# A change to a kernel

A Trainium2 kernel in Tile. Each change is traced through the code before it is run; then its result is given, and at the end why.

## The inputs

From the reference program:

~~~python
D_MODEL = 1024
BATCH = 1
SEQ = 2048
DEPTH = 1
CHUNK = 64
D_MIX = D_MODEL
D_A = D_MIX // 2
D_B = D_MIX - D_A
A_HEADS = 4
A_BLOCK = 128
A_HEAD_DIM = D_A // A_HEADS
B_HEADS = 4
B_DK = D_B // 2
B_DV = D_B
B_HEAD_K = B_DK // B_HEADS
B_HEAD_V = B_DV // B_HEADS
B_GATE_RANK = 16
B_GATE_TAU = 16.0
D_FF = 4 * D_MODEL
D_IN = 2 * D_A + 2 * B_DK + 2 * B_DV + B_GATE_RANK
EPS = 1e-6
kernel_name = "hybrid_gmlp_gla_sqrelu_sandwich"
_drawn_inputs = setup_inputs
def setup_inputs(seed: int = 0) -> dict:
    key = jax.random.key(seed)
    ks = jax.random.split(key, 20)
    n = jax.random.normal
    def gain(k, d):
        return 1.0 + 0.05 * n(k, (DEPTH, d), jnp.float32)
    return {
        "x": n(ks[0], (BATCH, SEQ, D_MODEL), jnp.float32),
        "pre_mix_g": gain(ks[1], D_MODEL),
        "w_in": n(ks[2], (DEPTH, D_MODEL, D_IN), jnp.float32) * D_MODEL ** -0.5,
        "gmlp_ln_g": gain(ks[3], D_A),
        "gmlp_ln_b": 0.02 * n(ks[4], (DEPTH, D_A), jnp.float32),
        "gmlp_ws": n(ks[5], (DEPTH, A_HEADS, A_BLOCK, A_BLOCK), jnp.float32) * A_BLOCK ** -0.5,
        "gmlp_bs": 1.0 + 0.1 * n(ks[6], (DEPTH, A_HEADS, A_BLOCK), jnp.float32),
        "gmlp_out_g": gain(ks[7], D_A),
        "gla_gate_w": n(ks[8], (DEPTH, B_GATE_RANK, B_DK), jnp.float32) * B_GATE_RANK ** -0.5,
        "gla_gate_b": 0.5 * n(ks[9], (DEPTH, B_DK), jnp.float32),
        "gla_out_g": gain(ks[10], B_DV),
        "w_out": n(ks[11], (DEPTH, D_MIX, D_MODEL), jnp.float32) * D_MIX ** -0.5,
        "post_mix_g": gain(ks[12], D_MODEL),
        "pre_ff_g": gain(ks[13], D_MODEL),
        "w_ff1": n(ks[14], (DEPTH, D_MODEL, D_FF), jnp.float32) * D_MODEL ** -0.5,
        "w_ff2": n(ks[15], (DEPTH, D_FF, D_MODEL), jnp.float32) * D_FF ** -0.5,
        "post_ff_g": gain(ks[16], D_MODEL),
    }
def setup_inputs(seed=0):
    import zlib
    import numpy as np
    out = dict(_drawn_inputs(seed))
    spreads = {}
    factors = {'gmlp_ln_g': 10.357,
     'gmlp_ln_b': 25.083,
     'gla_out_g': 2.869,
     'gmlp_bs': 3.854,
     'gmlp_out_g': 2.971}
    for name, (base, spread) in spreads.items():
        noise = np.random.default_rng([zlib.crc32(name.encode()), seed]).standard_normal(out[name].shape)
        drawn = base * np.exp(spread * noise) if base else spread * noise
        out[name] = __import__('jax').numpy.asarray(drawn.astype(out[name].dtype))
    for name, factor in factors.items():
        out[name] = (out[name] * factor).astype(out[name].dtype)
    return out
~~~

## The kernel

This version passes the check below. Parts that the changes do not touch are left out, as marked.

~~~python
from contextlib import ExitStack
import numpy as np
import concourse.bass as bass
import concourse.tile as tile
from concourse import mybir
from concourse._compat import with_exitstack
F32 = mybir.dt.float32
F32R = mybir.dt.float32r
U32 = mybir.dt.uint32
AF = mybir.ActivationFunctionType
ALU = mybir.AluOpType
PSUM = bass.MemoryType.PSUM
DRAM = bass.MemoryType.DRAM
P = 128
D = 1024
S = 2048
KT = D // P
DFF = 4 * D
EPS = 1e-6
TB = 512
NB = S // TB
TPB = TB // P
# ... lines 23 to 36 stand in the diff
    "k": [(1280, 256)],
    "g": [(2048, 512)],
    "v": [(512, 512)],
    "u": [(0, 512)],
}
class Jobs:
    def __init__(self):
        self.queue = []
        self.active = []
        self.now = 0
    def add(self, *jobs):
        self.queue.extend(jobs)
    def step(self):
        for j, (fn, most) in enumerate(self.queue):
            if len(self.active) >= 4:
                break
            if sum(x[0] == most for x in self.active) < most:
                self.active.append([most, fn(), 0])
                self.queue.pop(j)
                break
        for x in self.active:
            if x[2] <= self.now:
                wait = next(x[1], None)
                if wait is None:
                    self.active.remove(x)
                else:
                    x[2] = self.now + wait
                return True
        return False
    def tick(self, steps=1):
        self.now += 1
        for _ in range(steps):
            self.step()
    def drain(self):
        while self.queue or self.active:
            if not self.step():
                self.now += 1
@with_exitstack
def trunk(
    ctx: ExitStack, tc, x, xt, pre_mix_g, w_in, ln_g, ln_b, wst, bst, out_g, gate_w, gate_b,
    w_out, post_mix_g, pre_ff_g, w1, w2, post_ff_g, tri, sel, mask, ident_in, out,
):
    nc = tc.nc
    v, a, pe, pool, dma = nc.vector, nc.scalar, nc.tensor, nc.gpsimd, nc.sync
    ctx.enter_context(tc.manual_schedule(engines={mybir.EngineType.PE}))
    cst = ctx.enter_context(tc.tile_pool(name="cst", bufs=1))
# ... lines 83 to 94 stand in the diff
    dma.dma_start(gpre, pre_mix_g)
    ident = cst.tile([P, P], F32, name="ident")
    outg = cst.tile([P, KT], F32, name="outg")
    fgt = cst.tile([P, KT], F32, name="fgt")
    def slot(name, dt=F32, tag="big"):
        return big.tile([P, 512], dt, name=name, tag=tag, bufs=4 if tag == "four" else NBIG)
    def split_lo(out_lo, src, hi):
        v.tensor_tensor(out_lo, src, hi.bitcast(F32), ALU.subtract)
    def mm3(ps, ahi, alo, bhi, blo, start, stop):
        pe.matmul(ps, ahi, blo, start=start, stop=False)
        pe.matmul(ps, ahi, bhi, start=False, stop=False)
        pe.matmul(ps, alo, bhi, start=False, stop=stop)
    def bank(name, tag="mx"):
        return ps.tile([P, 512], F32, name=name, tag=tag)
    def rsqrt(small, ss, n, scale, name):
        r = small.tile([P, n], F32, name=f"rs_{name}", tag="rs", bufs=6)
        v.tensor_scalar(r, ss, scale, EPS, ALU.mult, ALU.add)
        pool.tensor_tensor(r, r, mhalf[:, :n], ALU.pow)
        return r
    lng = mix.tile([P, 512], F32, name="lng")
    lnb = mix.tile([P, 512], F32, name="lnb")
    gw = mix.tile([16, 256], F32, name="gw")
    gb = mix.tile([P, 256], F32, name="gb")
    wt = mix.tile([P, 512], F32, name="wt")
    bs = mix.tile([P, 4], F32, name="bs")
    msk = mix.tile([P, P], U32, name="msk")
    trif = mix.tile([P, 260], F32, name="trif")
    trir = mix.tile([P, 260], F32R, name="trir")
    stm = [mix.tile([P, 512], F32, name=f"stm{i}") for i in range(2)]
    qtm = [mix.tile([P, 512], F32, name=f"qtm{i}") for i in range(2)]
    pg = wp.tile([P, D], F32, name="pg", tag="pg")
    def consts():
        dma.dma_start(ident, ident_in)
        dma.dma_start(gw, gate_w)
        dma.dma_start(gb, gate_b.partition_broadcast(P))
        dma.dma_start(msk, mask)
        dma.dma_start(trif[:, 0:256], tri)
        dma.dma_start(trif[:, 256:258], sel)
        dma.dma_start(lng, ln_g.partition_broadcast(P))
        dma.dma_start(lnb, ln_b.partition_broadcast(P))
        dma.dma_start(wt, wst)
        dma.dma_start(bs, bst)
        dma.dma_start(outg, out_g)
        dma.dma_start(fgt, pre_ff_g)
        dma.dma_start(pg, post_mix_g.partition_broadcast(P))
        v.tensor_copy(trir[:, 0:258], trif[:, 0:258])
        v.memset(wt.rearrange("p (h i) -> p h i", h=4)[64:P, :, 0:64], 0.0)
        for s in stm + qtm:
            v.memset(s, 0.0)
    def stage(name):
        return wp.tile([P, 512], F32, name=name, tag="ws", bufs=NS)
    loads = {}
    def load_y(b, k):
        xs = stage(f"xt_{b}_{k}")
        dma.dma_start(xs, xt[k * P:(k + 1) * P, b * TB:(b + 1) * TB])
        hi, lo = slot(f"yh_{b}_{k}", F32R), slot(f"yl_{b}_{k}", F32R)
        a.activation(hi, xs, AF.Copy, scale=gpre[:, k:k + 1])
        v.scalar_tensor_tensor(lo, xs, gpre[:, k:k + 1], hi.bitcast(F32), ALU.mult, ALU.subtract)
        return hi, lo
    def load_w(name, src, cols, k, gain=None):
        st = stage(f"ws_{name}_{k}")
        at = 0
        for c0, c in cols:
# ... lines 158 to 165 stand in the diff
            split_lo(lo, st, hi)
        else:
            a.activation(hi, st, AF.Copy, scale=gain)
            v.scalar_tensor_tensor(lo, st, gain, hi.bitcast(F32), ALU.mult, ALU.subtract)
        return hi, lo
    def product(name, ks, lhs, rhs, evac, steps=1, before=None):
        pss = None
        for k in ks:
            if before:
                before(k)
            wh, wl = rhs(k)
            lh = [lhs(k, t) for t in range(TPB)]
            if pss is None:
                pss = [bank(f"pp_{name}_{t}", "mm") for t in range(TPB)]
            for t in range(TPB):
                mm3(pss[t][:, :wh.shape[-1]], *lh[t], wh, wl, k == ks[0], k == ks[-1])
            if k == ks[-1]:
                for t in range(TPB):
                    evac(t, pss[t][:, :wh.shape[-1]])
            jobs.tick(steps)
    def stats_x(b):
        ss = mix.tile([P, 2, TPB], F32, name=f"ssx{b}", tag="ssx", bufs=2)
        for t in range(TPB):
            for hf in range(2):
                xr = stage(f"xr_{b}_{t}_{hf}")
                i = b * TPB + t
                dma.dma_start(xr, x[i * P:(i + 1) * P, hf * 512:(hf + 1) * 512])
                a.activation(xr, xr, AF.Square, accum_out=ss[:, hf, t:t + 1])
                if (t, hf) != (TPB - 1, 1):
                    yield
        s1, s2 = ss[:, 0, :], ss[:, 1, :]
        v.tensor_tensor(s1, s1, s2, ALU.add)
        r = mix.tile([P, TPB], F32, name=f"rx{b}", tag="rx", bufs=2)
        v.tensor_scalar(r, s1, 1.0 / D, EPS, ALU.mult, ALU.add)
        pool.tensor_tensor(r, r, mhalf[:, :TPB], ALU.pow)
        rx[b] = r
    jobs = Jobs()
    rx = {}
    ys = {}
    z = {}
    ab = {}
    state = None
    def put(i, src, part):
        pt = bank(f"pt{i}_{part}")
        for k in range(4):
            pe.transpose(pt[:, k * P:(k + 1) * P], src[:, k * P:(k + 1) * P], ident)
        hi, lo = slot(f"abh{i}_{part}", F32R), slot(f"abl{i}_{part}", F32R)
        a.copy(hi, pt)
        split_lo(lo, pt, hi)
        ab[i, part] = (hi, lo)
    table = None
    def lookup(out_, in_, func, **kw):
        nonlocal table
        both = func in (AF.Exp, AF.Ln)
        pre = None
        if both and table != "ln":
            pre = tc.keep_in_program_order(a.preload_act_table_set("natural_log_exp_and_others"))
        r = a.activation(out_, in_, func, **kw)
        if pre is not None:
            tc.keep_in_program_order(r)
        if func != AF.Copy:
            table = "ln" if both else func
    def gla(i):
        nonlocal state
        qlr, kk, vb, sg = z.pop(("q", i)), z.pop(("k", i)), z.pop(("vb", i)), z.pop(("g", i))
        p0 = bank(f"lt{i}")
        pe.transpose(p0[0:16, 0:P], qlr[:, 256:272], ident)
        lrt = mix.tile([16, P], F32, name=f"lrt{i}", tag="lrt", bufs=2)
        v.tensor_copy(lrt, p0[0:16, 0:P])
        yield 1
        p1 = bank(f"gt{i}")
        pe.matmul(p1[:, 0:256], lrt, gw, start=True, stop=True)
        xs = mix.tile([P, 256], F32, name=f"xs{i}", tag="xs", bufs=2)
        v.tensor_tensor(xs, p1[:, 0:256], gb, ALU.add)
        e = mix.tile([P, 256], F32, name=f"e{i}", tag="e", bufs=2)
        a.activation(e, xs, AF.Abs)
        lookup(e, e, AF.Exp, scale=-1.0)
        lookup(e, e, AF.Ln, bias=1.0)
        v.scalar_tensor_tensor(xs, xs, 0.0, e, ALU.min, ALU.subtract)
        lah = mix.tile([P, 256], F32R, name=f"lah{i}", tag="lah", bufs=2)
        lal = mix.tile([P, 256], F32R, name=f"lal{i}", tag="lal", bufs=2)
        v.tensor_copy(lah, xs)
        split_lo(lal, xs, lah)
        yield 3
        p2 = bank(f"cm{i}")
        for n, m in ((0, 0), (256, P)):
            pe.matmul(p2[:, n:n + 256], trir[:, m:m + P], lal, start=True, stop=False)
            pe.matmul(p2[:, n:n + 256], trir[:, m:m + P], lah, start=False, stop=True)
        p3 = bank(f"dc{i}")
        for hf in range(2):
            sl = slice(hf * P, (hf + 1) * P)
            pe.matmul(p3[:, 2 * hf:2 * hf + 2], lal[:, sl], trir[:, 256:258], start=True, stop=False)
            pe.matmul(p3[:, 2 * hf:2 * hf + 2], lah[:, sl], trir[:, 256:258], start=False, stop=True)
# ... lines 259 to 262 left out
        lookup(e1, p2[:, 0:256], AF.Exp)
        lookup(e2, p2[:, 0:256], AF.Exp, scale=-1.0)
        lookup(e3, p2[:, 256:512], AF.Exp)
# ... lines 266 to 269 left out
        v.scalar_tensor_tensor(qe, qlr[:, 0:256], 0.125, e1, ALU.mult, ALU.mult)
        v.tensor_tensor(ke, kk, e2, ALU.mult)
        pool.tensor_tensor(kd, kk, e3, ALU.mult)
        yield 2
        p4 = bank(f"qk{i}")
# ... lines 275 to 278 left out
        a.copy(kt, p4[:, 256:512])
# ... lines 280 to 282 left out
        a.copy(qv[0:64, :, 0, :], pv[0:64])
        v.tensor_copy(qv[64:P, :, 1, :], pv[64:P])
        yield 1
        p5 = bank(f"sc{i}")
        for hf in range(2):
            sl = slice(hf * 256, (hf + 1) * 256)
            pe.matmul(p5[:, sl], kt[:, hf * P:(hf + 1) * P], qt[:, sl], start=True, stop=True)
        sm = stm[i % 2]
        v.copy_predicated(
            sm.rearrange("p (h i) -> p h i", h=4), msk.unsqueeze(1).broadcast_to([P, 4, P]),
            p5.rearrange("p (h i) -> p h i", h=4),
        )
        before = state
        if before is not None:
            sp = mix.tile([P, 256], F32, name=f"sp{i}", tag="sp", bufs=2)
            for hf in range(2):
                v.tensor_scalar(sp[:, hf * P:(hf + 1) * P], before[:, hf * P:(hf + 1) * P],
                                dec[:, 2 * hf:2 * hf + 1], None, ALU.mult)
        if i < NT - 1:
            p7 = bank(f"up{i}")
# ... lines 303 to 306 left out
            state = mix.tile([P, 256], F32, name=f"st{i}", tag="st", bufs=2)
            for hf in range(2):
                sl = slice(hf * P, (hf + 1) * P)
                if before is None:
                    v.tensor_copy(state[:, sl], p7[:, sl])
                else:
                    v.scalar_tensor_tensor(state[:, sl], before[:, sl], dec[:, 2 * hf + 1:2 * hf + 2],
                                           p7[:, sl], ALU.mult, ALU.add)
        yield 2
        p6 = bank(f"o{i}")
        for h in range(4):
            hs, hf = slice(h * P, (h + 1) * P), h // 2
            pe.matmul(p6[:, hs], sm[:, hs], vb[:, hs], start=True, stop=before is None)
            if before is not None:
                pe.matmul(p6[:, hs], qt[:, hs], sp[:, hf * P:(hf + 1) * P], start=False, stop=True)
        ss = mix.tile([P, 4], F32, name=f"sso{i}", tag="sso", bufs=2)
        for h in range(4):
            a.activation(jk(i, h), p6[:, h * P:(h + 1) * P], AF.Square,
                         accum_out=ss[:, h:h + 1])
        r = rsqrt(mix, ss, 4, 1.0 / P, f"o{i}")
        for h in range(4):
            hs = slice(h * P, (h + 1) * P)
            v.scalar_tensor_tensor(sg[:, hs], p6[:, hs], r[:, h:h + 1], sg[:, hs], ALU.mult, ALU.mult)
        yield 2
        put(i, sg, 1)
    def jk(i, h):
        return mix.tile([P, P], F32, name=f"jo{i}_{h}", tag="jo", bufs=1)
    def spatial(i):
        vv = z["v", i]
        st = mix.tile([P, 6], F32, name=f"bn{i}", tag="bn", bufs=2)
        v.bn_stats(st, vv)
        mv = mix.tile([P, 2], F32, name=f"mv{i}", tag="mv", bufs=2)
        v.bn_aggr(mv, st)
        r = rsqrt(mix, mv[:, 1:2], 1, 1.0, f"v{i}")
        v.scalar_tensor_tensor(vv, vv, mv[:, 0:1], lng, ALU.subtract, ALU.mult)
        v.scalar_tensor_tensor(vv, vv, r, lnb, ALU.mult, ALU.add)
        yield 2
        p0 = bank(f"mixd{i}")
        for h in range(4):
            hs = slice(h * P, (h + 1) * P)
            pe.matmul(p0[:, hs], wt[:, hs], vv[:, hs], start=True, stop=True)
        v.tensor_tensor(
            vv.rearrange("p (h c) -> p h c", h=4), p0.rearrange("p (h c) -> p h c", h=4),
            bs.unsqueeze(2).broadcast_to([P, 4, P]), ALU.add,
        )
        ab[i, 3] = True
    def gate(i):
        u, vv = z.pop(("u", i)), z.pop(("v", i))
        v.tensor_tensor(u, u, vv, ALU.mult)
        ss = mix.tile([P, 1], F32, name=f"ssa{i}", tag="ssa", bufs=2)
        a.activation(vv, u, AF.Square, accum_out=ss)
        r = rsqrt(mix, ss, 1, 1.0 / 512, f"a{i}")
        v.tensor_scalar(u, u, r, None, ALU.mult)
        yield 2
        put(i, u, 0)
    def finish(b, part):
        while b >= 0 and any((i, part) not in ab for i in range(b * TPB, (b + 1) * TPB)):
            if not jobs.step():
                jobs.now += 1
    mm_out = {}
    def out_evac(b, hf):
        def go(t, pst):
            i = b * TPB + t
            if hf == 0:
                h = wp.tile([P, D], F32, name=f"h{i}", tag="h", bufs=4)
                ss = wp.tile([P, 2], F32, name=f"ssm{i}", tag="ssm", bufs=5)
                mm_out[i] = (h, ss)
            h, ss = mm_out[i]
            cs = slice(hf * 512, (hf + 1) * 512)
            a.activation(h[:, cs], pst, AF.Square, accum_out=ss[:, hf:hf + 1])
            v.tensor_tensor(h[:, cs], pst, pg[:, cs], ALU.mult)
        return go
    def hpost(i):
        b, t = i // TPB, i % TPB
        h, ss = mm_out.pop(i)
        po_, tag, n = (f, "acc", 2) if i in (NT - 4, NT - 3) else (wp, "xr", 4)
        xr = po_.tile([P, D], F32, name=f"xq{i}", tag=tag, bufs=n)
        with tc.issue_after(loads[f"{min(b + 1, NB - 1)}_k"]):
            dma.dma_start(xr, x[i * P:(i + 1) * P, :])
        v.tensor_tensor(ss[:, 0:1], ss[:, 0:1], ss[:, 1:2], ALU.add)
        r = rsqrt(wp, ss[:, 0:1], 1, 1.0 / D, f"m{i}")
        v.scalar_tensor_tensor(h, h, r, xr, ALU.mult, ALU.add)
        dma.dma_start(h_d[i], h)
        a.activation(xr, h, AF.Square, accum_out=ss[:, 1:2])
        r = rsqrt(wp, ss[:, 1:2], 1, 1.0 / D, f"h{i}")
        a.activation(xr, h, AF.Copy, scale=r)
        yield LATER if i >= NT - 2 else 3
        for hf in range(2):
            pt = bank(f"ht{i}_{hf}")
            for k in range(4):
                c = hf * 512 + k * P
                pe.transpose(pt[:, k * P:(k + 1) * P], xr[:, c:c + P], ident)
            hs = wp.tile([P, 512], F32, name=f"hts{i}_{hf}", tag="hts", bufs=2)
            v.tensor_tensor(
                hs.rearrange("p (k t) -> p k t", k=4), pt.rearrange("p (k t) -> p k t", k=4),
                fgt[:, hf * 4:hf * 4 + 4].unsqueeze(2).broadcast_to([P, 4, P]), ALU.mult,
            )
            dma.dma_start(ht_d[b][:, hf * 4:hf * 4 + 4, t * P:(t + 1) * P],
                          hs.rearrange("p (k t) -> p k t", k=4))
            if hf == 0:
                yield 1
        ab[i, 2] = True
    def row(t):
        return slice(t * P, (t + 1) * P)
    def out_proj(b, steps=2):
        def before(hf, k):
            if k == 0:
                finish(b, 0)
            if k == 3:
                finish(b - 1, 2)
        for hf in range(2):
            product(
                f"o{b}_{hf}", [4, 5, 6, 7, 0, 1, 2, 3],
                lambda k, t: tuple(z_[:, row(k % 4)] for z_ in ab[b * TPB + t, k // 4]),
                lambda k: load_w(f"o{b}_{hf}", w_out, [(hf * 512, 512)], k, outg[:, k:k + 1]),
                out_evac(b, hf), steps, lambda k: before(hf, k),
            )
    def y(b):
        def part(k, t):
            if (b, k) not in ys:
                ys[b, k] = load_y(b, k)
            return tuple(z_[:, row(t)] for z_ in ys[b, k])
        return part
    def keep(b, key, func):
        def go(t, pst):
            i = b * TPB + t
            if key in "qk":
                zt = mix.tile([P, pst.shape[-1]], F32, name=f"z{key}_{i}", tag=f"z{key}", bufs=4)
            else:
                zt = slot(f"z{key}_{i}", tag="four" if key == "g" else "big")
            if func is None:
                v.tensor_scalar(zt, pst, rx[b][:, t:t + 1], None, ALU.mult)
            else:
                lookup(zt, pst, func, scale=rx[b][:, t:t + 1])
            z[key, i] = zt
        return go
    def group(b, g, func, before=None):
        product(f"{b}_{g}", range(KT), y(b), lambda k: load_w(f"{b}_{g}", w_in, GROUPS[g], k),
                keep(b, g, func), 2, before)
    for b in range(NB):
        tiles = range(b * TPB, (b + 1) * TPB)
        if b == 0:
            stats = stats_x(0)
            def before_g(k):
                if k >= 4:
                    next(stats, None)
                    next(stats, None)
            group(b, "g", AF.Silu, before_g)
        group(b, "vb", AF.Copy)
        if b == 0:
            with tc.issue_after(loads["0_vb"]):
                consts()
        group(b, "q", None)
        group(b, "k", None)
        if b > 0:
            group(b, "g", AF.Silu, lambda k: finish(b - 1, 1) if k == KT - 1 else None)
        jobs.add(*((lambda i=i: gla(i), 2) for i in tiles))
        if b > 0:
            out_proj(b - 1)
            jobs.add(*((lambda i=i - TPB: hpost(i), 3) for i in tiles))
        group(b, "v", AF.Gelu_apprx_tanh)
        jobs.add(*((lambda i=i: spatial(i), 4) for i in tiles))
        if b < NB - 1:
            stats = stats_x(b + 1)
            def before_u(k):
                next(stats, None)
                if k > 0:
                    ys[b + 1, k - 1] = load_y(b + 1, k - 1)
            group(b, "u", AF.Gelu_apprx_tanh, before_u)
            ys[b + 1, KT - 1] = load_y(b + 1, KT - 1)
        else:
            group(b, "u", AF.Gelu_apprx_tanh)
        finish(b, 3)
        jobs.add(*((lambda i=i: gate(i), 4) for i in tiles))
# ... lines 481 to 678 stand in the diff
    mid = 64
    tri = np.zeros((P, 256), np.float32)
    tri[:, :P] = np.where((i >= mid) & (j >= mid) & (j <= i), 1 / tau, 0) - np.where(
        (i < mid) & (j > i) & (j < mid), 1 / tau, 0
    )
    tri[:, P:] = np.where(j > i, 1 / tau, 0)
    sel = np.zeros((P, 2), np.float32)
    sel[:mid, 0] = 1 / tau
    sel[:, 1] = 1 / tau
    mask = (j <= i).astype(np.uint32)
    return tri, sel, mask, np.eye(P, dtype=np.float32)
def kernel(x, pre_mix_g, w_in, gmlp_ln_g, gmlp_ln_b, gmlp_ws, gmlp_bs, gmlp_out_g, gla_gate_w, gla_gate_b,
           gla_out_g, w_out, post_mix_g, pre_ff_g, w_ff1, w_ff2, post_ff_g):
    import concourse.bacc as bacc
    from concourse.bass_utils import run_bass_kernel_spmd
    def c(z):
        return np.ascontiguousarray(z)
    x2 = c(np.asarray(x)[0])
    tri, sel, mask, ident = _constants()
    ins = {
        "x": x2,
        "xt": c(x2.T),
        "pre_mix_g": c(np.asarray(pre_mix_g)[0].reshape(KT, P).T),
        "w_in": c(np.asarray(w_in)[0]),
        "ln_g": c(np.asarray(gmlp_ln_g)[0]),
        "ln_b": c(np.asarray(gmlp_ln_b)[0]),
        "wst": c(np.asarray(gmlp_ws)[0].transpose(2, 0, 1).reshape(P, 512)),
        "bst": c(np.asarray(gmlp_bs)[0].T),
        "out_g": c(np.concatenate([np.asarray(gmlp_out_g)[0], np.asarray(gla_out_g)[0]]).reshape(KT, P).T),
        "gate_w": c(np.asarray(gla_gate_w)[0]),
        "gate_b": c(np.asarray(gla_gate_b)[0]),
        "w_out": c(np.asarray(w_out)[0]),
        "post_mix_g": c(np.asarray(post_mix_g)[0]),
        "pre_ff_g": c(np.asarray(pre_ff_g)[0].reshape(KT, P).T),
        "w1": c(np.asarray(w_ff1)[0].reshape(KT, P, DFF // P, P).transpose(2, 1, 0, 3).reshape(DFF // P, P, D)),
        "w2": c(np.asarray(w_ff2)[0]),
        "post_ff_g": c(np.asarray(post_ff_g)[0]),
        "tri": tri,
        "sel": sel,
        "mask": mask,
        "ident": ident,
    }
    nc = bacc.Bacc("TRN2", target_bir_lowering=False, num_devices=1)
    aps = [nc.dram_tensor(f"in_{n}", z.shape, mybir.dt.from_np(z.dtype), kind="ExternalInput").ap()
           for n, z in ins.items()]
    out = nc.dram_tensor("out_0", (S, D), F32, kind="ExternalOutput").ap()
    with tile.TileContext(nc) as tc:
        trunk(tc, *aps, out)
    r = run_bass_kernel_spmd(nc, [{f"in_{n}": z for n, z in ins.items()}], core_ids=[0])
    return r.results[0]["out_0"].reshape(1, S, D)
~~~

## The check

Each version is built for the chip and then run in the instruction-level simulator with its race detector on. The run must end, and the outputs must be finite and agree with the reference within bounds. A version can fail by a data race, a semaphore race, a deadlock, NaN or inf, wrong values, a read of memory that it has not written, or a refusal by the build. The simulator fills memory that was never written with NaN and refuses most reads of bytes that still belong to an earlier tile. Tile gives a tile its slot at its first write; tiles of one tag take their slots in the order in which the code first writes them, while other ready work may be reordered; a deadlock over slots is found when the kernel is built.

## Change 1, to the kernel above

~~~diff
--- before.py
+++ after.py
@@ -23,14 +23,17 @@
 NT = S // P
 NBIG = 36
 NW = 6
+NW1 = 7
 NS = 5
 NQ = 16
-PASSES = [(0, 640), (640, 768), (1408, 640)]
-HM = 384
-DELAY = 3
-LASTV = 1
-AT = (0, 2)
+RP = 1024
+NP = S // RP
+H = RP // 2
+NPAIR = H // P
+NC = NQ // 2
+NSP = 36
 LATER = 6
+WINO = (("a11", "b11"), ("a12", "b21"), ("s2", "t2"), ("s3", "t3"), ("a22", "t4"), ("s1", "t1"), ("s4", "b22"))
 GROUPS = {
     "vb": [(1536, 512)],
     "q": [(1024, 256), (2560, 16)],
@@ -83,12 +86,16 @@
     dram = ctx.enter_context(tc.tile_pool(name="dram", bufs=1, space=DRAM))
     ps = ctx.enter_context(tc.tile_pool(name="ps", bufs=4, space=PSUM))
     wp = ctx.enter_context(tc.tile_pool(name="wp", bufs=1, reuse_waits="tile"))
+    wqp = ctx.enter_context(ExitStack())
+    wq = wqp.enter_context(tc.tile_pool(name="wq", bufs=1, side="right", reuse_waits="tile"))
     bigp = ctx.enter_context(ExitStack())
     big = bigp.enter_context(tc.tile_pool(name="big", bufs=1, reuse_waits="tile"))
     mixp = ctx.enter_context(ExitStack())
     mix = mixp.enter_context(tc.tile_pool(name="mix", bufs=1, side="right", reuse_waits="tile"))
     h_d = [dram.tile([P, D], F32, name=f"h_d{i}") for i in range(NT)]
     ht_d = [dram.tile([P, KT, TB], F32, name=f"ht_d{b}") for b in range(NB)]
+    f_d = [[dram.tile([P, 2, D], F32, name=f"f_d{p}_{q}") for q in range(NQ)] for p in range(NP)]
+    t_d = [{key: dram.tile([P, 2, 2, 512], F32, name=f"t_d{c}_{key}") for _, key in WINO} for c in range(NC)]
     mhalf = cst.tile([P, 4], F32, name="mhalf")
     v.memset(mhalf, -0.5)
     gpre = cst.tile([P, KT], F32, name="gpre")
@@ -158,8 +165,8 @@
             last = dma.dma_start(st[:, at:at + c], src[k * P:(k + 1) * P, c0:c0 + c])
             at += c
         loads[name] = last.ins
-        hi = wp.tile([P, 512], F32R, name=f"wh_{name}_{k}", tag="wh", bufs=NW)
-        lo = wp.tile([P, 512], F32R, name=f"wl_{name}_{k}", tag="wl", bufs=NW)
+        hi = wq.tile([P, 512], F32R, name=f"wh_{name}_{k}", tag="wh", bufs=NW)
+        lo = wq.tile([P, 512], F32R, name=f"wl_{name}_{k}", tag="wl", bufs=NW)
         hi, lo, st = hi[:, :at], lo[:, :at], st[:, :at]
         if gain is None:
             a.copy(hi, st)
@@ -481,198 +488,258 @@
     out_proj(NB - 1, 4)
     mixp.close()
     bigp.close()
-    f = ctx.enter_context(tc.tile_pool(name="f", bufs=1, reuse_waits="tile"))
-    fr = ctx.enter_context(tc.tile_pool(name="fr", bufs=1, side="right", reuse_waits="tile"))
-    pfg = wp.tile([P, D], F32, name="pfg", tag="pg")
-    dma.dma_start(pfg, post_ff_g.partition_broadcast(P))
+    wqp.close()
+    f1p = ctx.enter_context(ExitStack())
+    wf = f1p.enter_context(tc.tile_pool(name="wf", bufs=1, side="right", reuse_waits="tile"))
+    f = f1p.enter_context(tc.tile_pool(name="f", bufs=1, reuse_waits="tile"))
+    fr = f1p.enter_context(tc.tile_pool(name="fr", bufs=1, side="right", reuse_waits="tile"))
     jobs.add(*((lambda i=i: hpost(i), 4) for i in tiles))
     ht = {}
+    def plus(eng, out_, x_, y_):
+        eng.tensor_tensor(out_, x_, y_, ALU.add)
     def minus(eng, out_, x_, y_):
         eng.tensor_tensor(out_, x_, y_, ALU.subtract)
+    def right_sums(part, t1, t2):
+        def one():
+            minus(pool, t1, part["b12"], part["b11"])
+            minus(v, t2, part["b22"], t1)
+            part["t1"], part["t2"] = t1, t2
+        def three():
+            part["t3"] = part["b12"]
+            minus(pool, part["t3"], part["b22"], part["b12"])
+        def four():
+            part["t4"] = part["b21"]
+            minus(v, part["t4"], part["b21"], part["t2"])
+        return {"t2": one, "t3": three, "t4": four}
+    RIGHT = [key for _, key in WINO]
     def load_ht(p, ks):
-        t0, n = PASSES[p]
-        h = n // 2
-        part = {}
+        parts, steps = {}, {}
         for k in ks:
+            part = parts[k] = {}
             for c in range(2):
                 st = wp.tile([P, D], F32, name=f"hs{p}_{k}_{c}", tag="xr", bufs=4)
-                at = t0
-                while at < t0 + n:
-                    b, o = at // TB, at % TB
-                    m = min(TB - o, t0 + n - at)
-                    dma.dma_start(st[:, at - t0:at - t0 + m], ht_d[b][:, k + 4 * c, o:o + m])
-                    at += m
-                part[f"b{c + 1}1", k], part[f"b{c + 1}2", k] = st[:, 0:h], st[:, h:n]
-            for key in ("t1", "t2"):
-                part[key, k] = fr.tile([P, HM], F32, name=f"{key}_{p}_{k}", tag="c", bufs=5)[:, :h]
-        for key in ("b11", "t2", "b21", "t3", "t4", "t1", "b22"):
+                for n in range(2):
+                    dma.dma_start(st[:, n * H:(n + 1) * H], ht_d[2 * p + n][:, k + 4 * c, :])
+                part[f"b{c + 1}1"], part[f"b{c + 1}2"] = st[:, 0:H], st[:, H:RP]
+            steps[k] = right_sums(part, stage(f"t1_{p}_{k}"), stage(f"t2_{p}_{k}"))
+        for key in RIGHT:
             for k in ks:
-                if key == "t2":
-                    minus(pool, part["t1", k], part["b12", k], part["b11", k])
-                    minus(v, part["t2", k], part["b22", k], part["t1", k])
-                if key == "t3":
-                    part["t3", k] = part["b12", k]
-                    minus(pool, part["t3", k], part["b22", k], part["b12", k])
-                if key == "t4":
-                    part["t4", k] = part["b21", k]
-                    minus(v, part["t4", k], part["b21", k], part["t2", k])
+                if key in steps[k]:
+                    steps[k][key]()
             for k in ks:
                 po_, tag = (fr, "hta") if k < 2 else (f, "htb")
-                hi = po_.tile([P, HM], F32R, name=f"hh{p}_{k}_{key}", tag=tag, bufs=28)[:, :h]
-                lo = po_.tile([P, HM], F32R, name=f"hl{p}_{k}_{key}", tag=tag, bufs=28)[:, :h]
-                a.copy(hi, part[key, k])
-                split_lo(lo, part[key, k], hi)
+                hi = po_.tile([P, H], F32R, name=f"hh{p}_{k}_{key}", tag=tag, bufs=28)
+                lo = po_.tile([P, H], F32R, name=f"hl{p}_{k}_{key}", tag=tag, bufs=28)
+                a.copy(hi, parts[k][key])
+                split_lo(lo, parts[k][key], hi)
                 ht[p, key, k] = (hi, lo)
     lhs = {}
-    def left(name, x_, eng):
-        hi = wp.tile([P, 512], F32R, name=f"wh_{name}", tag="wh", bufs=NW)
-        lo = wp.tile([P, 512], F32R, name=f"wl_{name}", tag="wl", bufs=NW)
-        a.copy(hi, x_)
-        minus(eng, lo, x_, hi.bitcast(F32))
-        return hi, lo
     def prep(p, q):
         w = []
         for n in range(2):
             st = wp.tile([P, D], F32, name=f"w1s{p}_{q}_{n}", tag="xr", bufs=4)
             dma.dma_start(st, w1[2 * q + n])
             w += [st[:, 0:512], st[:, 512:D]]
-        a11, a12, a21, a22 = w
-        s1, s2, s3, s4 = (stage(f"s{p}_{q}_{j}") for j in range(4))
-        pool.tensor_tensor(s1, a21, a22, ALU.add)
-        minus(pool, s2, s1, a11)
-        minus(pool, s3, a11, a21)
-        minus(pool, s4, a12, s2)
-        parts = zip(("a11", "s2", "a12", "s3", "a22", "s1", "s4"), (a11, s2, a12, s3, a22, s1, s4))
-        for name, x_ in parts:
-            lhs[p, q, name] = left(f"{p}_{q}_{name}", x_, pool if p and q == 0 else v)
+        part = dict(zip(("a11", "a12", "a21", "a22"), w))
+        s1, s2 = (stage(f"s{p}_{q}_{j}") for j in range(2))
+        plus(pool, s1, part["a21"], part["a22"])
+        minus(pool, s2, s1, part["a11"])
+        part["s1"], part["s2"] = s1, s2
+        for name, _ in WINO:
+            if name == "s3":
+                part["s3"] = part["a21"]
+                minus(pool, part["s3"], part["a11"], part["a21"])
+            if name == "s4":
+                part["s4"] = part["a12"]
+                minus(pool, part["s4"], part["a12"], s2)
+            hi = wf.tile([P, 512], F32R, name=f"wh_{p}_{q}_{name}", tag="wh", bufs=NW1)
+            lo = wf.tile([P, 512], F32R, name=f"wl_{p}_{q}_{name}", tag="wl", bufs=NW1)
+            a.copy(hi, part[name])
+            split_lo(lo, part[name], hi)
+            lhs[p, q, name] = hi, lo
     def ff1(p, q):
-        h = PASSES[p][1] // 2
         if (p, q, "a11") not in lhs:
             prep(p, q)
         banks = {}
-        def prod(name, key):
+        def part(name, key, ks):
+            hi, lo = lhs[p, q, name]
+            if name not in banks:
+                banks[name] = bank(f"pf{p}_{q}_{name}", "mm")
+            for k in ks:
+                sl = slice(k * P, (k + 1) * P)
+                mm3(banks[name], hi[:, sl], lo[:, sl], *ht[p, key, k], k == 0, k == 3)
+        def prod(n):
+            name, key = WINO[n]
             if name not in banks:
                 part(name, key, range(4))
             jobs.tick(2)
             return banks[name]
-        def part(name, key, ks):
-            hi, lo = lhs[p, q, name]
-            ps_ = banks.setdefault(name, None)
-            if ps_ is None:
-                ps_ = banks[name] = bank(f"pf{p}_{q}_{name}", "mm")[:, :h]
-            for k in ks:
-                sl = slice(k * P, (k + 1) * P)
-                mm3(ps_, hi[:, sl], lo[:, sl], *ht[p, key, k], k == 0, k == 3)
-        def plus(out_, x_, y_):
-            v.tensor_tensor(out_, x_, y_, ALU.add)
-        def temp(name):
-            return fr.tile([P, HM], F32, name=f"c{p}_{q}_{name}", tag="c", bufs=5)[:, :h]
-        fh = [f.tile([P, 2 * HM], F32R, name=f"fh{p}_{q}_{n}", tag="fh", bufs=2) for n in range(2)]
-        fl = [f.tile([P, 2 * HM], F32R, name=f"fl{p}_{q}_{n}", tag="fl", bufs=2) for n in range(2)]
-        def finish_f(x_, n, j):
-            js = slice(j * h, (j + 1) * h)
+        po_, tag, n = (f, "tst", 2) if (p, q) == (0, 0) else (wp, "h", 4)
+        ux = po_.tile([P, D], F32, name=f"ux{p}_{q}", tag=tag, bufs=n)
+        uy = po_.tile([P, D], F32, name=f"uy{p}_{q}", tag=tag, bufs=n)
+        u1, u4, u2, u3 = ux[:, 0:H], ux[:, H:RP], uy[:, 0:H], uy[:, H:RP]
+        def square(x_):
             a.activation(x_, x_, AF.Relu)
             a.activation(x_, x_, AF.Square)
-            a.copy(fh[n][:, js], x_)
-            split_lo(fl[n][:, js], x_, fh[n][:, js])
         if q == 0:
-            first = (("a11", "b11"), ("s2", "t2"), ("a12", "b21"), ("s3", "t3"))
             for ks in ((0, 1), (2, 3)):
-                for name, key in first:
+                for name, key in WINO[:4]:
                     part(name, key, ks)
-        u1, u2, u3, u4 = temp("u1"), temp("u2"), temp("u3"), temp("u4")
-        a.copy(u1, prod("a11", "b11"))
-        plus(u2, u1, prod("s2", "t2"))
-        plus(u1, u1, prod("a12", "b21"))
-        finish_f(u1, 0, 0)
-        plus(u3, u2, prod("s3", "t3"))
-        plus(u4, u3, prod("a22", "t4"))
-        finish_f(u4, 1, 0)
-        p5 = prod("s1", "t1")
-        plus(u2, u2, p5)
-        plus(u3, u3, p5)
-        finish_f(u3, 1, 1)
-        plus(u2, u2, prod("s4", "b22"))
-        finish_f(u2, 0, 1)
-        return list(zip(fh, fl))
-    def tail(i, x_, r, p):
-        if p + 1 < len(PASSES):
-            hr = [stage(f"hr{i}_{hf}") for hf in range(2)]
-        else:
-            hrow = wp.tile([P, D], F32, name=f"hr{i}", tag="xr", bufs=4)
-            hr = [hrow[:, 0:512], hrow[:, 512:D]]
-        for hf in range(2):
-            dma.dma_start(hr[hf], h_d[i][:, hf * 512:(hf + 1) * 512])
-        eng = v if i >= NT - LASTV else pool
-        for hf in range(2):
-            cs = slice(hf * 512, (hf + 1) * 512)
-            eng.tensor_tensor(x_[:, cs], x_[:, cs], pfg[:, cs], ALU.mult)
-        for hf in range(2):
-            cs = slice(hf * 512, (hf + 1) * 512)
-            v.scalar_tensor_tensor(hr[hf], x_[:, cs], r, hr[hf], ALU.mult, ALU.add)
-            dma.dma_start(out[i * P:(i + 1) * P, cs], hr[hf])
-        yield 0
-    tails = []
+        p1 = prod(0)
+        a.copy(u2, p1)
+        p2 = prod(1)
+        plus(v, u1, u2, p2)
+        square(u1)
+        plus(v, u2, u2, prod(2))
+        plus(v, u3, u2, prod(3))
+        plus(v, u4, u3, prod(4))
+        square(u4)
+        dma.dma_start(f_d[p][q][:, 0, :], ux)
+        p5 = prod(5)
+        plus(v, u3, u3, p5)
+        square(u3)
+        plus(v, u2, u2, p5)
+        plus(v, u2, u2, prod(6))
+        square(u2)
+        dma.dma_start(f_d[p][q][:, 1, :], uy)
+    def prep_right(q):
+        c, kk = q // 2, q % 2
+        w = []
+        for n in range(2):
+            st = wp.tile([P, D], F32, name=f"w2s{q}_{n}", tag="xr", bufs=4)
+            i = 2 * q + n
+            dma.dma_start(st, w2[i * P:(i + 1) * P, :])
+            w += [st[:, 0:512], st[:, 512:D]]
+        part = dict(zip(("b11", "b12", "b21", "b22"), w))
+        steps = right_sums(part, stage(f"v1_{q}"), stage(f"v2_{q}"))
+        for key in RIGHT:
+            if key in steps:
+                steps[key]()
+            ts = f.tile([P, 2, 512], F32R, name=f"ts{q}_{key}", tag="tst", bufs=2)
+            a.copy(ts[:, 0, :], part[key])
+            split_lo(ts[:, 1, :], part[key], ts[:, 0, :])
+            dma.dma_start(t_d[c][key][:, kk, :, :], ts.bitcast(F32))
     load_ht(0, (0, 1))
     prep(0, 0)
     load_ht(0, (2, 3))
-    for p in range(len(PASSES)):
-        t0, nt = PASSES[p][0] // P, PASSES[p][1] // P
-        acc = [None] * nt
+    for p in range(NP):
         for q in range(NQ):
-            fs = ff1(p, q)
-            w2s = []
-            for n in range(2):
-                c = 2 * q + n
-                w2h = f.tile([P, D], F32R, name=f"w2h{p}_{c}", tag="w2h", bufs=2)
-                w2l = f.tile([P, D], F32R, name=f"w2l{p}_{c}", tag="w2l", bufs=2)
-                if (p, q) == (0, 0):
-                    cuts = [(slice(at, at + 512), stage(f"w2s{p}_{c}_{at}")) for at in (0, 512)]
+            ff1(p, q)
+            if q == 0:
+                jobs.drain()
+            if q % 2:
+                prep_right((p * NQ + q) // 2)
+            if q == NQ - 1 and p + 1 < NP:
+                jobs.drain()
+                prep(p + 1, 0)
+                load_ht(p + 1, (0, 1))
+                load_ht(p + 1, (2, 3))
+    f1p.close()
+    g = ctx.enter_context(tc.tile_pool(name="g", bufs=1, reuse_waits="tile"))
+    ga = ctx.enter_context(tc.tile_pool(name="ga", bufs=1, side="right", reuse_waits="tile"))
+    gt = ctx.enter_context(tc.tile_pool(name="gt", bufs=1, side="right", reuse_waits="tile"))
+    gb_ = ctx.enter_context(tc.tile_pool(name="gb", bufs=1, side="right", reuse_waits="tile"))
+    pfg = wp.tile([P, D], F32, name="pfg", tag="pg")
+    dma.dma_start(pfg, post_ff_g.partition_broadcast(P))
+    left, acc = {}, {}
+    def load_f(p, c):
+        parts = []
+        for kk in range(2):
+            fx = wp.tile([P, D], F32, name=f"fx{p}_{c}_{kk}", tag="xr", bufs=4)
+            fy = wp.tile([P, D], F32, name=f"fy{p}_{c}_{kk}", tag="xr", bufs=4)
+            q = 2 * c + kk
+            dma.dma_start(fx, f_d[p][q][:, 0, :])
+            dma.dma_start(fy, f_d[p][q][:, 1, :])
+            parts.append({"a11": fx[:, 0:H], "a12": fx[:, H:RP], "a21": fy[:, 0:H], "a22": fy[:, H:RP]})
+        for kk, part in enumerate(parts):
+            s1, s2 = (stage(f"r{p}_{c}_{kk}_{j}") for j in range(2))
+            plus(pool, s1, part["a21"], part["a22"])
+            minus(pool, s2, s1, part["a11"])
+            part["s1"], part["s2"] = s1, s2
+        for name, _ in WINO:
+            for kk, part in enumerate(parts):
+                if name == "s3":
+                    part["s3"] = part["a21"]
+                    minus(pool, part["s3"], part["a11"], part["a21"])
+                if name == "s4":
+                    part["s4"] = part["a12"]
+                    minus(pool, part["s4"], part["a12"], part["s2"])
+            for kk, part in enumerate(parts):
+                hi = g.tile([P, H], F32R, name=f"sh{p}_{c}_{kk}_{name}", tag="s", bufs=NSP)
+                lo = g.tile([P, H], F32R, name=f"sl{p}_{c}_{kk}_{name}", tag="s", bufs=NSP)
+                a.copy(hi, part[name])
+                split_lo(lo, part[name], hi)
+                left[p, c, name, kk] = hi, lo
+            yield
+    def new_acc(p, n, r):
+        po_, bufs = (ga, 12) if n < 3 else (gb_, 16)
+        acc[p, n, r] = po_.tile([P, 512], F32, name=f"acc{p}_{n}_{r}", tag="acc", bufs=bufs)
+        return acc[p, n, r]
+    def norm(p, i, x_, ss, late):
+        hr = wp.tile([P, D], F32, name=f"hr{i}", tag="h", bufs=4)
+        dma.dma_start(hr, h_d[i])
+        v.tensor_tensor(ss[:, 0:1], ss[:, 0:1], ss[:, 1:2], ALU.add)
+        r = rsqrt(g, ss[:, 0:1], 1, 1.0 / D, f"f{i}")
+        for hf in range(2):
+            cs = slice(hf * 512, (hf + 1) * 512)
+            v.scalar_tensor_tensor(x_[hf], x_[hf], r, pfg[:, cs], ALU.mult, ALU.mult)
+            plus(v if late else pool, hr[:, cs], hr[:, cs], x_[hf])
+            dma.dma_start(out[i * P:(i + 1) * P, cs], hr[:, cs])
+    def square_sum(x_, ss):
+        jq = g.tile([P, 512], F32, name=f"jq{bank_no[0]}", tag="jq", bufs=1)
+        bank_no[0] += 1
+        a.activation(jq, x_, AF.Square, accum_out=ss)
+    bank_no = [0]
+    def ff2(p, c, ahead):
+        last = c == NC - 1
+        sums = {}
+        for n, (name, key) in enumerate(WINO):
+            tt = gt.tile([P, 2, 2, 512], F32R, name=f"tt{p}_{c}_{key}", tag="tt", bufs=3)
+            dma.dma_start(tt.bitcast(F32), t_d[c][key])
+            for r in range(NPAIR):
+                if last and n == 0:
+                    for m in range(2):
+                        sums[r, m] = g.tile([P, 2], F32, name=f"ssf{p}_{r}_{m}", tag="ssf", bufs=8)
+                if last and n in (1, 2):
+                    plus(pool, acc[p, n, r], acc[p, n, r], acc[p, 0, r])
+                if last and n in (3, 4):
+                    plus(pool, acc[p, n, r], acc[p, n, r], acc[p, n - 1, r])
+                ps_ = bank(f"po{p}_{c}_{n}_{r}", "mm" if bank_no[0] % 2 else "mx")
+                bank_no[0] += 1
+                rs = slice(r * P, (r + 1) * P)
+                for kk in range(2):
+                    hi, lo = left[p, c, name, kk]
+                    mm3(ps_, hi[:, rs], lo[:, rs], tt[:, kk, 0, :], tt[:, kk, 1, :], kk == 0, kk == 1)
+                if c == 0:
+                    a.copy(new_acc(p, n, r), ps_)
                 else:
-                    cuts = [(slice(0, D), wp.tile([P, D], F32, name=f"w2s{p}_{c}", tag="xr", bufs=4))]
-                for cs, st in cuts:
-                    dma.dma_start(st, w2[c * P:(c + 1) * P, cs])
-                    a.copy(w2h[:, cs], st)
-                    minus(pool if p and q == 0 and n == 1 else v, w2l[:, cs], st, w2h[:, cs].bitcast(F32))
-                w2s.append((w2h, w2l))
-            if q == NQ - 1 and p + 1 < len(PASSES):
-                prep(p + 1, 0)
-            if q == NQ - 1 and p + 1 < len(PASSES) and AT[0] < 0:
-                load_ht(p + 1, (0, 1))
-            for t in range(nt):
-                i = t0 + t
-                last = q == NQ - 1
-                if q == 0:
-                    if t < 4:
-                        acc[t] = wp.tile([P, D], F32, name=f"acc{i}", tag="h", bufs=4)
-                    else:
-                        acc[t] = f.tile([P, D], F32, name=f"acc{i}", tag="acc", bufs=2)
-                if last:
-                    ss = f.tile([P, 2], F32, name=f"ssf{i}", tag="ssf", bufs=6)
-                for hf in range(2):
-                    cs = slice(hf * 512, (hf + 1) * 512)
-                    po = bank(f"po{q}_{i}_{hf}")
-                    for n in range(2):
-                        mm3(po, fs[n][0][:, row(t)], fs[n][1][:, row(t)], w2s[n][0][:, cs], w2s[n][1][:, cs],
-                            n == 0, n == 1)
-                    jobs.tick(1)
-                    if q == 0:
-                        a.copy(acc[t][:, cs], po)
-                    else:
-                        v.tensor_tensor(acc[t][:, cs], acc[t][:, cs], po, ALU.add)
-                    if last:
-                        a.activation(po, acc[t][:, cs], AF.Square, accum_out=ss[:, hf:hf + 1])
-                if last:
-                    v.tensor_tensor(ss[:, 0:1], ss[:, 0:1], ss[:, 1:2], ALU.add)
-                    r = rsqrt(f, ss[:, 0:1], 1, 1.0 / D, f"f{i}")
-                    tails.append(lambda i=i, x_=acc[t], r=r, p=p: tail(i, x_, r, p))
-                    if t >= DELAY or p + 1 == len(PASSES):
-                        next(tails.pop(0)(), None)
-                    if p + 1 < len(PASSES) and t in AT:
-                        k = 2 * AT.index(t)
-                        load_ht(p + 1, (k, k + 1))
-        jobs.add(*((x_, 1) for x_ in tails))
-        tails = []
+                    plus(v, acc[p, n, r], acc[p, n, r], ps_)
+                if not last:
+                    continue
+                x_ = acc[p, n, r]
+                i, j = p * 2 * NPAIR + r, p * 2 * NPAIR + NPAIR + r
+                late = p == NP - 1 and r >= NPAIR - 2
+                if n == 1:
+                    square_sum(x_, sums[r, 0][:, 0:1])
+                elif n == 4:
+                    square_sum(x_, sums[r, 1][:, 0:1])
+                elif n == 5:
+                    plus(pool, acc[p, 3, r], acc[p, 3, r], x_)
+                    plus(pool, acc[p, 2, r], acc[p, 2, r], x_)
+                    plus(pool, acc[p, 6, r], acc[p, 6, r], acc[p, 2, r])
+                    square_sum(acc[p, 3, r], sums[r, 1][:, 1:2])
+                    norm(p, j, (acc[p, 4, r], acc[p, 3, r]), sums[r, 1], late)
+                elif n == 6:
+                    square_sum(x_, sums[r, 0][:, 1:2])
+                    norm(p, i, (acc[p, 1, r], x_), sums[r, 0], late)
+            next(ahead, None)
+    steps = [(p, c) for p in range(NP) for c in range(NC)]
+    for _ in load_f(*steps[0]):
+        pass
+    for n, pc in enumerate(steps):
+        ahead = load_f(*steps[n + 1]) if n + 1 < len(steps) else iter(())
+        next(ahead, None)
+        ff2(*pc, ahead)
 def _constants():
     tau = 16.0
     j, i = np.arange(P)[:, None], np.arange(P)[None, :]
~~~

### Trace

1. The hunks, in order.
- Constants: NW1=7, RP=1024, NP=2, H=512, NPAIR=4, NC=8, NSP=36, WINO. PASSES, HM, DELAY, LASTV and AT go.
- Pools: a right-side pool `wq`; DRAM tiles `f_d` (32 of [P,2,D]) and `t_d` (56 of [P,2,2,512]).
- `load_w`: tags wh/wl move from `wp` to `wq`.
- FF phase: pools `wf`, `f`, `fr`; new `right_sums`, `load_ht`, `prep`, `ff1`, `prep_right` (tags xr, ws, wh, wl, hta, htb, tst, h; banks mm).
- Second phase: pools `g`, `ga`, `gt`, `gb`; `load_f`, `new_acc`, `norm`, `square_sum`, `ff2` (tags s, acc, tt, ssf, jq, xr, ws, h, rs; banks mm and mx).

2. Do the pools close in stack order? On the right, `wq` then `mix` open; `mixp.close()` precedes `wqp.close()`. On the left, `big` sits above `wp`. In `f1p` the order wf, f, fr unwinds in reverse. The last `load_w` is in `out_proj(NB - 1, 4)`, before `wqp.close()`. Mixer-phase bytes are unchanged, since 24 KiB only changed pools.

3. Space, FF1 phase, small tiles padded to 32 B.
- wp: pg 4096 + ws 10240 + h 16384 + xr 16384 + hts 4096 + ssm 160 + rs 192 = 51552.
- cst: 640.
- f: htb 57344 + tst 8192 + acc 8192 (the `hpost` tiles 12 and 13) = 73728.
- fr: 57344. wf: 28672.
- Sum 211936. The Trainium skill (SBUF page) gives 224 less 16 KiB, so about 208 KiB, leaving about 900 bytes.

Second phase: g is 73728+2048+256+192=76224, ga 24576, gb 32768, gt 24576, with wp and cst 52192: 210336. Both fit, the first narrowly.

4. Is the algebra of `ff1` right? With t4 = b21 - t2: u2=P1; u1=P1+a12·b21=C11; u2+=s2·t2; u3=u2+s3·t3; u4=u3+a22·t4=C21, the negated t4 matching the added sign. u3+=p5=C22; u2+=p5, += s4·b22 = C12. Operands: s1=a21+a22, s2=s1-a11, s3=a11-a21, s4=a12-s2, t1=b12-b11, t2=b22-t1, t3=b22-b12. All seven products match their sums.

5. In-place operands: t3 overwrites b12 after t1 was formed; t4 overwrites b21 only after key b21 was copied, since RIGHT runs b11, b21, t2, t3, t4, t1, b22. s3 overwrites a21 after s1; s4 overwrites a12 after a12's copy, being WINO's last. Each old value has had its final read by then.

6. Layout between phases. ux=[ff0,tok0 | ff1,tok0], uy=[ff0,tok1 | ff1,tok1]. `load_f` takes a11=fx[:,0:H], a12=fx[:,H:RP], a21 and a22 from fy: rows are tokens, columns ff blocks. w2 rows 2q give b11/b12 and 2q+1 give b21/b22, the same ff blocks as `w1[2 * q + n]`. `prep_right((p * NQ + q) // 2)` at odd q gives 0..7 for p=0 (q=1→0, q=15→7) and 8..15 for p=1. Every kk of all eight c is therefore written before `t_d[c][key]` is read.

7. Final sums in `ff2` at c=7. n=1: acc1+=acc0 gives C11. n=2: acc2+=acc0. n=3: acc3+=acc2. n=4: acc4+=acc3 gives C21. n=5: acc3+=P5 (C22), acc2+=P5, acc6+=acc2; n=6 adds the last product: C12. Squares go C11→[r,0] col 0, C12→[r,0] col 1, C21→[r,1] col 0, C22→[r,1] col 1. Row tiles are i=8p+r and j=8p+4+r. Could `norm` of j spoil something still needed? It scales acc4 and acc3, and acc6 reads acc2, so no.

8. PSUM. Tags mm and mx have 4 banks each. At q=0 four mm banks open together, each with its own group (start k==0, stop k==3), interleaved but in separate banks. Product 4 takes the bank freed by `a.copy(u2, p1)`, whose destination needs no later matmul. In `ff2`, `square_sum` also raises `bank_no`; this shifts the parity only, and each bank is released by its own copy or add. Pool operands are all SBUF, which the PSUM page's ban on GpSimd requires.

9. Could slots deadlock around the last hposts? h12..h15 hold all four h slots during `ff1(0,0)`; ux and uy there use `f` tag tst. Then `if q == 0: jobs.drain()` emits the transposes before `ff1(0,1)` wants h. xq12 and xq13 use acc in `f`. xq14 and xq15 follow the four `load_ht(0,(2,3))` tiles, which are freed by copies into 28 fresh htb slots with no matmul needed. `load_ht` holds 4 xr and 4 of 5 ws. hta: 2 k × 7 keys × 2 = 28, equal to bufs.

10. The change of pass: `prep(1,0)` and `load_ht(1,...)` come after `ff1(0,15)`, so the matmuls releasing wh, wl, hta and htb are already earlier on the tensor queue. Their sources ht_d[2], ht_d[3] were written by jobs drained at q=0. `load_ht(0)` reads only ht_d[0..1], whose tiles were finished in earlier blocks.

11. Tag "s": one step has 7×2×2=28 tiles. Before n=0 the next step adds 4: 32. After product n, the current step has 6-n names pending and the next reaches n+2, so 8 names or 32 tiles, under 36. xr: the next step's four loads begin after the previous generator emitted its last name. acc: 3×4=12 in ga, 4×4=16 in gb; the p=1 tiles wait for reads emitted in p=0. ssf needs 8. Each product needs one tile of the tt ring of 3.

12. First reads: ux and uy are each fully written by u1,u4 and u2,u3 before their stores. `ts` has both halves written before its store. `tt` is filled whole through `tt.bitcast(F32)`. These bytes were already rounded to F32R by the copy and `split_lo` in `prep_right`, and both sides of the DMA are F32, so no cast is asked of the sync queue (only SWDGE casts, per the DMA page). Does a builder check object to an F32R operand filled by a DMA? The Trainium skill does not say, and no printed line shows one.

13. Precision: the hi/lo three-product scheme is kept for both matmuls, and the added cancellation in FF2 is a few sums of similar magnitude, so finite and close values are expected.

14. Weighing: no fault was followed to a failure. The riskiest new access is the DRAM round trip of `t_d` into `tt`, closed by the `prep_right` index covering 0..15 and by Tile's tracking of the DRAM tiles. The remaining risks are the margin of about 900 bytes and a possible builder check on F32R. The forecast is a pass.

Verdict before the run: it passes the check (chance of passing: 79 in 100).

### Result

The version passed the check. It also gave the right result on a Trainium2 chip.

## Why change 1 passed

A near version deadlocked:

~~~text
DeadlockException: Deadlock detected!
Tile wh_1_0_s4_11013 (needed by I-11015, InstTensorCopy from kernel.py::554) is waiting for a slot of tag 'wh' of pool 'wq' (bufs=6); all of that tag's slots are held by wh_1_0_a11_10987, wh_1_0_a12_10991, wh_1_0_a22_11004, wh_1_0_s1_11008, wh_1_0_s2_10995, wh_1_0_s3_11000.
Tile hs1_1_1_11028 (needed by I-11029, InstDMACopy from kernel.py::519) is waiting for a slot of tag 'xr' of pool 'wp' (bufs=4); all of that tag's slots are held by hs1_0_0_11017, hs1_0_1_11020, hs1_1_0_11025, w1s1_0_0_10979.
If the tiles on a line above must be live at the same time, raise bufs= for their tag or give some of them another tag.
[cut]
~~~

From that version to this one:

~~~diff
--- before.py
+++ after.py
@@ -24,4 +24,5 @@
 NBIG = 36
 NW = 6
+NW1 = 7
 NS = 5
 NQ = 16
@@ -488,5 +489,7 @@
     mixp.close()
     bigp.close()
+    wqp.close()
     f1p = ctx.enter_context(ExitStack())
+    wf = f1p.enter_context(tc.tile_pool(name="wf", bufs=1, side="right", reuse_waits="tile"))
     f = f1p.enter_context(tc.tile_pool(name="f", bufs=1, reuse_waits="tile"))
     fr = f1p.enter_context(tc.tile_pool(name="fr", bufs=1, side="right", reuse_waits="tile"))
@@ -550,6 +553,6 @@
                 part["s4"] = part["a12"]
                 minus(pool, part["s4"], part["a12"], s2)
-            hi = wq.tile([P, 512], F32R, name=f"wh_{p}_{q}_{name}", tag="wh", bufs=NW)
-            lo = wq.tile([P, 512], F32R, name=f"wl_{p}_{q}_{name}", tag="wl", bufs=NW)
+            hi = wf.tile([P, 512], F32R, name=f"wh_{p}_{q}_{name}", tag="wh", bufs=NW1)
+            lo = wf.tile([P, 512], F32R, name=f"wl_{p}_{q}_{name}", tag="wl", bufs=NW1)
             a.copy(hi, part[name])
             split_lo(lo, part[name], hi)
@@ -633,5 +636,4 @@
                 load_ht(p + 1, (2, 3))
     f1p.close()
-    wqp.close()
     g = ctx.enter_context(tc.tile_pool(name="g", bufs=1, reuse_waits="tile"))
     ga = ctx.enter_context(tc.tile_pool(name="ga", bufs=1, side="right", reuse_waits="tile"))
~~~

The tightest place is the change of pass: `prep(p + 1, 0)` is written before both `load_ht(p + 1, ...)` calls. `prep` makes seven `wh` and seven `wl` tiles, one for each name in `WINO`, and none is released until matmuls of `ff1(1,0)` run. `bufs=NW1` with `NW1 = 7` in pool `wf` lets all seven be written with no such matmul.

The near version had `bufs=NW`, six. Its message shows `wh_1_0_s4` waiting while the other six names hold the slots. The s4 operand is built in place in a12, the second half of `w1s1_0_0`, so that tile keeps an `xr` slot. The three tiles `hs1_0_0`, `hs1_0_1` and `hs1_1_0` fill the rest, and `hs1_1_1` waits. The first left slot frees only after a11's matmuls over `(2, 3)`. On the tensor queue these follow all four products over `(0, 1)`, and a12 with b21 at k=1 needs `hs1_1_1`. That closes the cycle, which is likely the one the cut message describes.

Pass 0 likely escaped with six: `load_ht(0, (0, 1))` came before `prep(0, 0)`, and a11's last matmuls need only b11, from `hs0_2_0` and `hs0_3_0`.

The trace in hindsight. The forecast was right. One detail of step 10 is false, without harm: the jobs drained at `q == 0` wrote only `ht_d[3]`, since `finish(b - 1, 2)` inside `out_proj(NB - 1, 4)` had already completed the jobs that write `ht_d[2]`. The deciding place belongs to step 10, but on slots that step covers only the release of the old tiles by `ff1(0,15)`, which also held in the near version. The seven new `wh` tiles were never counted against `NW1 = 7`, nor was the `xr` slot kept by s4 in a12 followed; step 3 uses the fourteen tiles only for space. The sums recount: 211936 and 210336 bytes against about 208 KiB, a margin of about 900. The build and run settle step 3's space doubt, step 9's slot doubt and step 12's doubt about an F32R operand filled by DMA. Step 13's precision was judged by estimate; the passing check and the right result on the chip settle it for these inputs.

To carry over. When a schedule prepares the next pass's operands before loading the other operand its matmuls need, count the tiles of each tag written before the first releasing matmul against `bufs`. Then follow which staging slots a blocked copy keeps, in-place temporaries among them.
